# A change to a kernel

A Trainium2 kernel in Tile. Each change is traced through the code before it is run; then its result is given, and at the end why.

## The inputs

From the reference program:

~~~python
D_MODEL = 1024
BATCH = 1
SEQ = 256
DEPTH = 2
HEAD_DIM = 64
QBLK = 128
SPARSE_QCHUNK = 32
NEG_INF = -1e30
EPS = 1e-6
NSA_HEADS = 4
CMP_BLOCK = 32
CMP_STRIDE = 16
CMP_HIDDEN = 256
SEL_BLOCK = 64
SEL_TOPK = 8
NSA_WINDOW = 512
FORCE_BONUS = 1e4
SWA_HEADS = 4
SWA_KV_HEADS = 2
SWA_WINDOW = 128
MOBA_HEADS = 4
MOBA_BLOCK = 256
MOBA_TOPK = 3
MLA_HEADS = 4
MLA_Q_RANK = 384
MLA_KV_RANK = 128
MLA_NOPE = 64
MLA_ROPE = 32
MLA_V = 64
ROPE_THETA = 10000.0
N_BRANCH = 4
BRANCH_WIDTH = 256
N_GROUPS = 4
EXPERTS_PER_GROUP = 8
N_EXPERTS = N_GROUPS * EXPERTS_PER_GROUP
TOPK_IN_GROUP = 2
D_EXPERT = 256
MOE_BLOCK = 128
QK_NSA_Q = 0
QK_NSA_KC = 1
QK_NSA_KS = 2
QK_NSA_KW = 3
QK_SWA_Q = 4
QK_SWA_K = 5
QK_MOBA_Q = 6
QK_MOBA_K = 7
QK_MLA_Q = 8
QK_MLA_K = 9
N_QK = 10
D_IN = sum(IN_SIZES)
kernel_name = 'hybrid_nsa_swa_moba_mla_hmoe_trunk'
_drawn_inputs = setup_inputs
def setup_inputs(seed: int = 0) -> dict:
    key = jax.random.key(seed)
    ks = jax.random.split(key, 24)
    f32 = jnp.float32
    L = DEPTH
    D = D_MODEL
    def nrm(k, shape, fan_in, s=1.0):
        return (s * fan_in ** -0.5) * jax.random.normal(k, shape, f32)
    def gain(k, shape):
        return 1.0 + 0.05 * jax.random.normal(k, shape, f32)
    return {
        'x': jax.random.normal(ks[0], (BATCH, SEQ, D), f32),
        'c': jax.random.normal(ks[1], (BATCH, D), f32),
        'w_ada': nrm(ks[2], (L, D, 6 * D), D, 0.5),
        'b_ada': 0.02 * jax.random.normal(ks[3], (L, 6 * D), f32),
        'norm_gain': gain(ks[4], (L, 2, D)),
        'w_in': nrm(ks[5], (L, D, D_IN), D),
        'qk_gain': gain(ks[6], (L, N_QK, HEAD_DIM)),
        'cmp_pe': 0.02 * jax.random.normal(ks[7], (L, 2, CMP_BLOCK, HEAD_DIM), f32),
        'cmp_w1': nrm(ks[8], (L, 2, CMP_BLOCK * HEAD_DIM, CMP_HIDDEN), CMP_BLOCK * HEAD_DIM),
        'cmp_w2': nrm(ks[9], (L, 2, CMP_HIDDEN, HEAD_DIM), CMP_HIDDEN),
        'swa_sinks': jax.random.normal(ks[10], (L, SWA_HEADS), f32),
        'lat_gain_q': gain(ks[11], (L, MLA_Q_RANK)),
        'lat_gain_kv': gain(ks[12], (L, MLA_KV_RANK)),
        'rope_gain': gain(ks[13], (L, 2, MLA_ROPE)),
        'w_uq': nrm(ks[14], (L, MLA_Q_RANK, MLA_HEADS * (MLA_NOPE + MLA_ROPE)), MLA_Q_RANK),
        'w_ukv': nrm(ks[15], (L, MLA_KV_RANK, MLA_HEADS * (MLA_NOPE + MLA_V)), MLA_KV_RANK),
        'w_branch': nrm(ks[16], (L, N_BRANCH, BRANCH_WIDTH, D), BRANCH_WIDTH),
        'w_out': nrm(ks[17], (L, D, D), D),
        'w_coarse': nrm(ks[18], (L, D, N_GROUPS), D),
        'b_coarse': 0.01 * jax.random.normal(ks[19], (L, N_GROUPS), f32),
        'w_fine': nrm(ks[20], (L, D, N_EXPERTS), D),
        'b_fine': 0.01 * jax.random.normal(ks[21], (L, N_EXPERTS), f32),
        'w13': nrm(ks[22], (L, N_EXPERTS, D, 2 * D_EXPERT), D),
        'w2': nrm(ks[23], (L, N_EXPERTS, D_EXPERT, D), D_EXPERT),
    }
def setup_inputs(seed=0):
    import zlib
    import numpy as np
    out = dict(_drawn_inputs(seed))
    spreads = {}
    factors = {'qk_gain': 5.55,
     'cmp_pe': 8.0,
     'swa_sinks': 14.029,
     'lat_gain_q': 8.0,
     'lat_gain_kv': 6.852,
     'rope_gain': 7.624,
     'b_coarse': 7.047,
     'b_fine': 8.0}
    for name, (base, spread) in spreads.items():
        noise = np.random.default_rng([zlib.crc32(name.encode()), seed]).standard_normal(out[name].shape)
        drawn = base * np.exp(spread * noise) if base else spread * noise
        out[name] = jnp.asarray(drawn.astype(out[name].dtype))
    for name, factor in factors.items():
        out[name] = (out[name] * factor).astype(out[name].dtype)
    return out
~~~

## The kernel

This version passes the check below. Parts that the changes do not touch are left out, as marked.

~~~python
import math
from contextlib import ExitStack
import concourse.bass as bass
import concourse.tile as tile
from concourse import mybir
from concourse.bass import ds
from concourse._compat import with_exitstack
FT = mybir.dt.float32
FR = mybir.dt.float32r
BF = mybir.dt.bfloat16
I32 = mybir.dt.int32
U32 = mybir.dt.uint32
AF = mybir.ActivationFunctionType
OP = mybir.AluOpType
AX = mybir.AxisListType
S, D, DEPTH = 256, 1024, 2
KT = D // 128
# ... lines 18 to 26 left out
C_ID, C_DM, C_DW, C_MK, C_CM, C_VIS, C_COS, C_SIN, C_IOTA, C_EI, C_SL, C_TRI, C_N = (
# ... lines 28 to 95 left out
            sbuf = all(a.tensor.name[:2] not in ("at", "mm") for a in [out] + ins)
# ... lines 97 to 131 left out
def kernel_body(ctx, tc, x_in, c_in, w_ada, b_ada, norm_gain, w_in, qk_gain, cmp_pe, cmp_w1, cmp_w2,
# ... lines 133 to 136 left out
    V, A, G, T = (Engine(M, e, g) for e, g in zip("VAGP", (nc.vector, nc.scalar, nc.gpsimd, nc.tensor)))
    SL = _slopes()
    cst = ctx.enter_context(tc.tile_pool(name="cst", bufs=1))
    sb = ctx.enter_context(tc.tile_pool(name="sb", bufs=1))
    ps = ctx.enter_context(tc.tile_pool(name="ps", bufs=1, space=bass.MemoryType.PSUM))
# ... lines 142 to 145 left out
    def T_(tag, shape, dt=FT):
        t = sb.tile(shape, dt, name=tag, tag=tag, bufs=TAGS[tag])
        M.tile(tag, TAGS[tag], t.tensor.name)
        return t
    def pg(shape, dt=FT):
        return T_("pg", shape, dt)
    def at(shape, dt=FT):
        t = ps.tile(shape, dt, name="at", tag="at", bufs=4)
        M.tile("at", 4, t.tensor.name)
        return t
    def mmb():
        t = ps.tile([128, 512], FT, name="mm", tag="mm", bufs=4)
        M.tile("mm", 4, t.tensor.name)
        return t
    plan, tiles, free = [], {}, {"ring": NRING, "pg": 0}
# ... lines 161 to 204 left out
    def plan_key(key):
# ... lines 206 to 218 left out
        elif kind == "mla":
            unit(key, (0, 1152, 384, dap(w_uq, l * 384 * 384, [[384, 128], [128 * 384, 3], [1, 384]])),
                 (1152, 1664, None, dap(w_ukv, l * 128 * 512, [[512, 128], [1, 512]])))
        elif kind == "br":
            unit(key, (0, 2048, 1024, dap(w_branch, (l * 4 + key[2]) * 256 * D, [[D, 128], [128 * D, 2], [1, D]])))
        elif kind == "out":
            _, _, n, hf = key
            unit(key, (0, 2048, 512, dap(w_out, (l * D + hf * 512) * D + n * 512, [[D, 128], [128 * D, 4], [1, 512]])))
        elif kind == "w13":
            _, _, e, hf = key
            two(key, 512, w13, ((l * NE + e) * D + hf * 512) * 512, 512)
        else:
            _, _, e, k = key
            unit(key, (0, 1024, None, dap(w2, ((l * NE + e) * DE + k * 128) * D, [[D, 128], [1, D]])), tag="pg")
    x = cst.tile([128, 2, D], FT, name="x")
    K = cst.tile([128, C_TRI], FT, name="K")
# ... lines 235 to 238 left out
    def load_rows(l, eng):
        t = prow[l] = T_("smb", [R_N, 128])
        eng.dma_start(t[R_NORM:R_NORM + 16], dap(norm_gain, l * 2 * D, [[128, 16], [1, 128]]))
# ... lines 242 to 249 left out
        for i in range(2):
            eng.dma_start(t[R_B + 16 * i:R_B + 16 * i + 16], dap(b_ada, (6 * l + 3 * i) * D, [[128, 16], [1, 128]]))
    def load_weights(l):
        wr[l] = T_("wr", [128, KT, 40])
        G.memset(wr[l][:, :, 4:8], 0.0)
        nc.sync.dma_start(wr[l][:, :, 0:4], dap(w_coarse, l * D * 4, [[4, 128], [512, KT], [1, 4]]))
        nc.sync.dma_start(wr[l][:, :, 8:40], dap(w_fine, l * D * 32, [[32, 128], [4096, KT], [1, 32]]))
# ... lines 257 to 260 left out
    def load_rest():
        for l in range(DEPTH):
            t = cst.tile([128, 2, 32], FT, name=f"rgain{l}")
            nc.sync.dma_start(t, dap(rope_gain, l * 64, [[0, 128], [32, 2], [1, 32]]))
            rgain.append(t)
            t = cst.tile([128, 4], FT, name=f"sink{l}")
            nc.sync.dma_start(t, dap(swa_sinks, l * 4, [[0, 128], [1, 4]]))
            sink.append(t)
            yield
        for l in range(DEPTH):
# ... lines 271 to 274 left out
            rb.append(t)
# ... lines 276 to 279 left out
    ID = K[:, C_ID:C_ID + 128]
    one = cst.tile([128, 1], FT, name="one")
    V.memset(one, 1.0)
    ones = one.to_broadcast([128, 128])
    prm, prs, mlg, nsink = [], [], [], []
    def params(l):
        p = mmb()[:, 0:R_N]
        T.transpose(p, prow[l], ID[0:R_N, 0:R_N])
        t = cst.tile([128, R_N], FT, name=f"prm{l}")
        V.tensor_copy(t, p)
        prm.append(t)
# ... lines 291 to 294 left out
        mlg.append(m)
    def slopes(l):
        s = cst.tile([128, 6], FT, name=f"prs{l}")
        for b, r in enumerate((0, 4, 6)):
            V.tensor_tensor(s[:, 2 * b:2 * b + 2], K[:, C_SL + 2 * b:C_SL + 2 * b + 2],
                            prm[l][:, R_QK + r:R_QK + r + 1].to_broadcast([128, 2]), op=OP.mult)
        prs.append(s)
    def sinks(l):
        n = cst.tile([128, 4], FT, name=f"nsink{l}")
        V.tensor_scalar(n, sink[l], -1.0, None, op0=OP.mult)
        nsink.append(n)
    def sm(n):
        return T_("sm", [128, n])
    def rsqrt(ss, n, inv, eng=None):
        v, y, t, u = sm(n), sm(n), sm(n), sm(n)
# ... lines 310 to 316 left out
        if E is V:
# ... lines 318 to 329 left out
    cs = cst.tile([128, KT], FT, name="cs")
    def silu_c():
        c = at([128, 8])
        T.transpose(c, crow, ID[0:8, 0:8])
        th, u = sm(8), sm(8)
        A.activation(th, c, AF.Tanh, scale=0.5)
        V.scalar_tensor_tensor(u, th, 1.0, c, op0=OP.add, op1=OP.mult)
        V.tensor_scalar(cs, u, 0.5, None, op0=OP.mult)
    MOD = {}
    strips = cst.tile([128, 2], FT, name="strips")
    V.tensor_tensor(strips, ID[:, 0:64:32], ID[:, 64:128:32], op=OP.add)
    four = cst.tile([128, 1], FT, name="four")
    V.tensor_tensor(four, strips[:, 0:1], strips[:, 1:2], op=OP.add)
    PART = ("sh1", "sc1", "g1", "sh2", "sc2", "g2")
    def put(l, part, src):
        m = cst.tile([128, 8], FT, name=f"mod{l}{part}")
        r = R_B + 8 * (part if part < 2 else part - 1)
        V.tensor_tensor(m, src, prm[l][:, r:r + 8], op=OP.add)
        MOD[l, PART[part]] = m
        if part in (1, 4):
            i = part // 4
# ... lines 351 to 361 stand in the diff
            if k == 0:
                st["p"] = mmb()
                if part == 5:
                    t = pg([128, D])
                    G.dma_start(t[0:1], dap(b_ada, (6 * l + part) * D, [[D, 1], [1, D]]))
                    MOD[l, "g2"] = t
            for j in range(4):
                kt = 2 * k + j // 2
                T.matmul(st["p"][32 * j:32 * j + 32], cs[:, kt:kt + 1].to_broadcast([128, 32]),
                         piece(("ada", l, part, k), 512 * j, 512), start=k == 0, stop=k == 3 and (part < 5 or j > 1))
            done(("ada", l, part, k))
            if part == 5 and k == 3:
                for n in range(2):
                    T.matmul(st["p"][32 * n:32 * n + 32], one[0:1].to_broadcast([1, 32]),
                             MOD[l, "g2"][0:1, 512 * n:512 * n + 512], start=False, stop=True)
        def evac():
# ... lines 378 to 389 stand in the diff
            A.activation(MOD[l, "g2"][:, 512 * n:512 * n + 512], p, AF.Copy)
        u = [(None, lambda k=k: mm(k), ("ada", l, part, k), 0.9) for k in range(4)]
        u.append((None, evac, None, 0))
        return u + ([(None, lambda n=n: rows(n), None, 0) for n in range(2)] if part == 5 else [(None, cols, None, 0)])
    def ada_v(l, part):
        st = {}
        def mul(k, i):
            if k == i == 0:
                st["a"] = GT[l] if part == 2 else pg([128, D])
            w = piece(("ada", l, part, k), 1024 * i, 1024)
            a, c = st["a"], cs[:, 2 * k + i:2 * k + i + 1]
            if k == i == 0 and part != 2:
# ... lines 402 to 404 left out
            if i == 1:
                done(("ada", l, part, k))
        def sums():
            p = mmb()
            for n in range(2):
                T.matmul(p[64 * n:64 * n + 64], one.to_broadcast([128, 64]), st["a"][:, 512 * n:512 * n + 512], start=True,
                         stop=True)
# ... lines 412 to 421 stand in the diff
                a = st["a"][:, 512 * n:512 * n + 512]
                T.matmul(p, ones, a, start=True, stop=True)
                A.activation(a, p, AF.Copy, scale=0.5)
            MOD[l, "g1"] = st["a"]
        u = [(None, lambda k=k, i=i: mul(k, i), ("ada", l, part, k), 0) for k in range(4) for i in range(2)]
        return u + [(None, f, None, 0) for f in ((rows,) if part == 2 else (sums, cols))]
    GT = {}
    def gate_tile(l):
        GT[l] = pg([128, D])
        G.memset(GT[l], 0.0)
        G.dma_start(GT[l][0:1], dap(b_ada, (6 * l + 2) * D, [[D, 1], [1, D]]))
    def router_bias(l):
        r = T_("smb", [128, 40])
        def products():
            t = T_("gt", [128, KT, 40])
            V.tensor_tensor(t, wr[l], MOD[l, "sh2"][:, :, None].to_broadcast([128, KT, 40]), op=OP.mult)
            V.tensor_reduce(r, t.rearrange("p k e -> p e k"), axis=AX.X, op=OP.add)
        def total():
            p = at([128, 40])
# ... lines 441 to 444 left out
    def square_sum(ss, t, n, eng_in):
        j = T_("gt", [128, 512])
        A.activation(j[:, 0:eng_in.shape[1]], eng_in, AF.Square, accum_out=ss[:, 2 * n + t:2 * n + t + 1])
    def rstd_of(ss, eng=None):
        s2 = sm(2)
        V.tensor_reduce(s2, ss.rearrange("p (s t) -> p t s", t=2), axis=AX.X, op=OP.add)
        return rsqrt(s2, 2, 1.0 / D, eng or V)
    def transpose_bank(src, q):
        p = at([128, 2, 256])
        for i in range(2):
            for t in range(2):
                kt = 2 * q + i
                T.transpose(p[:, i, 128 * t:128 * t + 128], src[t][:, 128 * kt:128 * kt + 128], ID)
        return p
    XT = {}
    def norms(l):
        if l == 0:
            H["ss"] = sm(4)
            for n in range(2):
                for t in range(2):
                    square_sum(H["ss"], t, n, x[:, t, 512 * n:512 * n + 512])
                turn(n)
        XT["rs"] = rstd_of(H["ss"], G if l else V)
        XT["d"] = T_("gt", [128, 2, 128])
        for t in range(2):
            V.tensor_scalar(XT["d"][:, t], ID, XT["rs"][:, t:t + 1], None, op0=OP.mult)
# ... lines 471 to 477 stand in the diff
            XT[q] = transpose_bank([x[:, 0], x[:, 1]], q)
    def split(hi, lo, src):
        A.activation(hi, src, AF.Copy)
        V.tensor_tensor(lo, src, hi, op=OP.subtract)
    H = {}
    def gemm_units(l, c, n, fin, h=("hh", "hl")):
        st = {}
# ... lines 485 to 490 left out
        def mm(k):
            if k == 0:
                st["p"] = [mmb(), mmb()]
            w = st.pop(k)
            hh, hl = (H[i][k // 4] for i in h)
            for i, (a, b) in enumerate(((hh, 0), (hl, 0), (hh, 1))):
                for t in range(2):
                    T.matmul(st["p"][t][:, :n], a[:, k % 4, 128 * t:128 * t + 128], w[:, b, :n],
                             start=k == 0 and i == 0, stop=k == KT - 1 and i == 2)
            if k == KT - 1:
                fin(st["p"])
        return [(lambda k=k: spl(k), lambda k=k: mm(k), ("in", l, c, k // 4), 0, lambda M, k=k: M.ready[st[k].tensor.name])
                for k in range(KT)]
    R, VV, GL = {}, {}, {}
    def chunk_fin(c):
        def f(p):
            def cp(dst, src):
                A.activation(dst, src, AF.Copy)
            if 0 < c < 4:
                R[c] = pg([128, 2, 512])
            for t in range(2):
# ... lines 512 to 519 left out
                elif c == 2:
# ... lines 521 to 523 left out
                elif c == 3:
                    cp(R[c][:, t, 0:256], q[:, 0:256])
                    cp(VV["C"][:, t], q[:, 256:512])
                elif c == 4:
# ... lines 528 to 536 left out
    def first_fin(p):
        H["c0"] = p
    def shift_row(l):
        p = mmb()
        for k in range(KT):
            j = k % 4
            w = tiles[("in", l, 0, k // 4)][:, j * 512:j * 512 + 512]
# ... lines 544 to 563 stand in the diff
        a = MOD[l, "A1"][:, kt:kt + 1]
        A.activation(hi, XT[kt // 2][:, kt % 2], AF.Copy, scale=a)
        V.scalar_tensor_tensor(lo, XT[kt // 2][:, kt % 2], a, hi, op0=OP.mult, op1=OP.subtract)
    def normed(l, kt):
        a, b = MOD[l, "A1"][:, kt:kt + 1], MOD[l, "sh1"][:, kt:kt + 1]
        g = T_("gt", [128, 256])
# ... lines 570 to 576 stand in the diff
        def fin(p):
            st["t"] = []
            for t in range(2):
                g = T_("gt", [128, 512])
                A.activation(g, p[t], AF.Tanh, scale=0.5)
                st["t"].append(g)
        def spl(k):
            w = tiles[("br", l, b)][:, k * D + 512 * h:k * D + 512 * h + 512]
# ... lines 585 to 588 left out
        def proj(k):
            if k == 0:
                st["p"] = [mmb(), mmb()]
            w, o = st.pop(k), OT[b]
            for i, (a, c) in enumerate(((0, 0), (1, 0), (0, 1))):
# ... lines 594 to 609 left out
    def out_units(l):
        st = {"w": {}}
# ... lines 612 to 626 left out
        def mm(f, k, c0, c1):
            if f == 0 and k == 0:
                st["acc", c0] = [mmb()[:, 0:c1 - c0], mmb()[:, 0:c1 - c0]]
            w = st["w"].pop((f, k, c0))[:, :, 0:c1 - c0]
            hi, lo = st["m", f]
            for j, (a, b) in enumerate(((hi, 0), (lo, 0), (hi, 1))):
# ... lines 633 to 643 left out
    def prep(raw, n, groups):
# ... lines 645 to 649 left out
        ss = sm(2 * n)
# ... lines 651 to 655 left out
        for col, heads, copies, dst in groups:
            h0 = col // 64
            for t in range(2):
                o = xn[:, t, dst:dst + 64 * heads * copies].rearrange("p (h c d) -> p h c d", c=copies, d=64)
                i = r4[:, t, h0:h0 + heads, None, :].to_broadcast([128, heads, copies, 64])
                s = y[:, t, h0:h0 + heads, None, None].to_broadcast([128, heads, copies, 64])
# ... lines 662 to 664 left out
    def pairs(xn, col, n, dst, gain):
        p = at([128, 2, 256])
        for i in range(n):
            for t in range(2):
                T.transpose(p[:, i, 128 * t:128 * t + 128], xn[:, t, col + 128 * i:col + 128 * i + 128], ID)
# ... lines 670 to 674 left out
    def scores(qf, kf, i):
        p = [at([128, 384]) for _ in range(2)]
# ... lines 677 to 681 left out
    def biased(p, i, slopes, table):
        s = pg([128, 2, 384])
        tab = K[:, table:table + 256]
        m = sm(4)
        m3 = m.rearrange("p (t e) -> p t e", t=2)
        for e in range(2):
            c = -1.0 if slopes is None else slopes[2 * i + e]
            V.tensor_tensor_reduce(s[:, e, 0:128], p[e][:, 0:128], tab[:, 128:256], c, BIG, OP.add, OP.min, m3[:, 0, e:e + 1])
            V.tensor_tensor_reduce(s[:, e, 128:384], p[e][:, 128:384], tab, c, BIG, OP.add, OP.min, m3[:, 1, e:e + 1])
        return s, m3
    def exps(s, m3, i, sinks):
        su = sm(4)
        su3 = su.rearrange("p (t e) -> p t e", t=2)
        es = None
        if sinks is not None:
            V.tensor_tensor(m3, m3, sinks[1][:, None, 2 * i:2 * i + 2].to_broadcast([128, 2, 2]), op=OP.min)
            es = sm(4)
            G.tensor_tensor(es.rearrange("p (t e) -> p t e", t=2), m3,
                            sinks[0][:, None, 2 * i:2 * i + 2].to_broadcast([128, 2, 2]), op=OP.add)
        for e in range(2):
            A.activation(s[:, e, 0:128], s[:, e, 0:128], AF.Exp, bias=m3[:, 0, e:e + 1], scale=-1.0,
                         accum_out=su3[:, 0, e:e + 1])
            A.activation(s[:, e, 128:384], s[:, e, 128:384], AF.Exp, bias=m3[:, 1, e:e + 1], scale=-1.0,
                         accum_out=su3[:, 1, e:e + 1])
        if es is not None:
# ... lines 707 to 809 left out
        G.tensor_tensor(oa, oa, ob, op=OP.add)
# ... lines 811 to 817 left out
    def compressed(l, kT2, qT, gg, oa):
# ... lines 819 to 839 left out
        page = pg([128, 1024])
# ... lines 841 to 844 left out
        A.activation(th, hid, AF.Tanh, scale=0.5)
        yield
        V.scalar_tensor_tensor(th, th, 1.0, hid, op0=OP.add, op1=OP.mult)
# ... lines 848 to 903 left out
        V.tensor_tensor(s, s, bc(m), op=OP.subtract)
# ... lines 905 to 915 left out
        V.tensor_tensor(s, s, bc(rcc), op=OP.mult)
# ... lines 917 to 966 left out
    def g_mla(l):
# ... lines 968 to 971 left out
        ss = sm(6)
# ... lines 973 to 990 left out
        for i in range(2):
            p = at([128, 2, 256])
            for j in range(2):
                for t in range(2):
                    c = 256 * i + 128 * j
                    T.transpose(p[:, j, 128 * t:128 * t + 128], xn[:, t, c:c + 128], ID)
# ... lines 997 to 1004 left out
        for t in range(2):
            p = at([128, 384])
            for k in range(3):
                T.matmul(p, cT[:, k, 128 * t:128 * t + 128], w[:, 384 * k:384 * k + 384], start=k == 0, stop=k == 2)
            p2 = at([128, 512])
            T.matmul(p2, cT[:, 3, 128 * t:128 * t + 128], w[:, 1152:1664], start=True, stop=True)
            A.activation(q[:, t], p, AF.Copy)
            A.activation(kv[:, t], p2, AF.Copy)
# ... lines 1013 to 1018 left out
        ss = sm(24)
# ... lines 1020 to 1034 left out
        V.tensor_tensor(rot[:, :, 0:4], q4[:, :, :, 64:96], y[:, 1, :, :, None].to_broadcast([128, 2, 4, 32]),
                        op=OP.mult)
        for t in range(2):
            G.tensor_tensor(rot[:, t, 0:4], rot[:, t, 0:4], rgain[l][:, 0, None, :].to_broadcast([128, 4, 32]),
                            op=OP.mult)
            G.tensor_tensor(rot[:, t, 4], rot[:, t, 4], rgain[l][:, 1], op=OP.mult)
        V.tensor_tensor(f[0][:, :, :, 0:64], q4[:, :, :, 0:64], y[:, 0, :, :, None].to_broadcast([128, 2, 4, 64]),
                        op=OP.mult)
        V.tensor_tensor(f[1][:, :, :, 0:64], kv4[:, :, :, 0:64], y[:, 2, :, :, None].to_broadcast([128, 2, 4, 64]),
                        op=OP.mult)
        yield
        for t in range(2):
            co = K[:, C_COS + 16 * t:C_COS + 16 * t + 16][:, None, :].to_broadcast([128, 5, 16])
            si = K[:, C_SIN + 16 * t:C_SIN + 16 * t + 16][:, None, :].to_broadcast([128, 5, 16])
# ... lines 1049 to 1055 left out
        V.tensor_tensor(ro[:, :, :, 0:16], ro[:, :, :, 0:16], tm[:, :, :, 0:16], op=OP.subtract)
        V.tensor_tensor(ro[:, :, :, 16:32], ro[:, :, :, 16:32], tm[:, :, :, 16:32], op=OP.add)
        V.tensor_copy(f[0][:, :, :, 64:96], ro[:, :, 0:4])
        V.tensor_copy(f[1][:, :, :, 64:96], ro[:, :, 4:5].to_broadcast([128, 2, 4, 32]))
        yield 1
        qk = []
        for i in range(2):
            for hp in range(2):
                p = at([96, 2, 256])
                for j in range(2):
                    for t in range(2):
                        T.transpose(p[:, j, 128 * t:128 * t + 128], f[i][:, t, 2 * hp + j], ID)
                if hp == 0:
                    qk.append(pg([96, 4, 256]))
                V.tensor_scalar(qk[i][:, 2 * hp:2 * hp + 2], p, mlg[l][0:96, i:i + 1], None, op0=OP.mult)
                yield 1
        yield from attend(lambda h: qk[0][:, h], lambda h: qk[1][:, h],
                          lambda h, k: kv4[:, k, h, 64:128], None, C_MK, turned(3))
    AHEAD = 4
    MARG = 0.2
# ... lines 1076 to 1083 stand in the diff
    ORDER = "c1 c2 c3 c4 c5 g10 g11 p10 p11 g00 g01 p00 p01 g20 g21 p20 p21 g30 g31 p30 p31"
    BRANCHES = [int(o[1]) for o in ORDER.split() if o[0] == "p" and o[2] == "1"]
    PRE = {1: ada_pe(1, 4)}
    ON_PE = ((0, 3), (1, 3), (1, 0))
    def ada(l, part):
        return (ada_pe if (l, part) in ON_PE else ada_v)(l, part)
    def fill_list(l):
# ... lines 1091 to 1100 left out
        for o in ORDER.split():
            if o[0] == "c":
                base += gemm_units(l, int(o[1]), CH[int(o[1])][1], chunk_fin(int(o[1])))
            elif o[0] == "g":
# ... lines 1105 to 1116 left out
        if l == 0:
            rest = load_rest()
            side = [(None, lambda: load_weights(0), None, 0)]
            side += [(None, lambda: next(rest, None), None, 0)] * 8
# ... lines 1121 to 1126 left out
        side = [(len(first) + int(every * (i + 1)), x_) for i, x_ in enumerate(side)]
# ... lines 1128 to 1131 left out
        for i, x_ in enumerate(base):
            keys.append(x_[2])
            keys += extra.get(i, [])
            while n < len(side) and i + 1 >= side[n][0]:
                keys.append(side[n][1][2])
                n += 1
        keys += [x_[1][2] for x_ in side[n:]] + [x_[2] for x_ in out]
        return base + out, side, len(base) + 6, keys
    P1 = 2
# ... lines 1141 to 1147 stand in the diff
    fills = [fill_list(l) for l in range(DEPTH)]
    def plan_all():
        seen = set()
        def add(key):
            if key is not None and key not in seen:
                seen.add(key)
                plan_key(key)
# ... lines 1155 to 1169 left out
            for p in range(NE // 2):
                for hf in range(2):
                    for e in range(2):
                        add(("w13", l, 2 * p + e, hf))
                for k in range(2):
                    for e in range(2):
                        add(("w2", l, 2 * p + e, k))
# ... lines 1177 to 1184 stand in the diff
                        break
                    s[0]()
                    pos["out"] += 1
                pos["s"] += 1
        def step():
            m = fill[pos["m"]]
            m[1]()
            if m[0] is not None and m[0] != "need":
                pos["out"] -= 1
            pos["m"] += 1
            pos["s"] = max(pos["s"], pos["m"])
        def when():
            if pos["m"] >= limit and pos["side"] < len(side) or pos["m"] >= len(fill):
                return None
            m = fill[pos["m"]]
            if m[0] == "need":
                return 0.0 if m[1]() else None
            if m[0] is None:
                return 0.0 if (m[2] is None or m[2] in tiles) and held[0] <= 3 else None
            return m[4](M) if pos["s"] > pos["m"] else None
        def aside(force):
            if pos["side"] == len(side):
                return False
            at_, u = side[pos["side"]]
            if u[2] is not None and u[2] not in tiles or held[0] > 3:
                return False
            if not force:
                busy, now = M.t["V"] - M.t["P"], M.t["P"]
                if pos["due"] > now or pos["m"] < at_ - (EARLY if busy < VIDLE else 0) or busy > VBUSY and pos["m"] < at_ + LATE:
# ... lines 1214 to 1216 left out
            pos["due"] = max(pos["due"], M.last + MARG)
            pos["side"] += 1
# ... lines 1219 to 1221 left out
        OT.clear()
        if l:
            load_weights(l)
        M.reset()
        for i, t in enumerate(t for key, t in tiles.items() if key[0] != "w2"):
            M.t["D"] = M.ready[t.tensor.name] = LOADED[l][1] * max(0.0, i - LOADED[l][0])
        for i in ("uh", "ul"):
# ... lines 1229 to 1238 stand in the diff
        else:
            A.dma_start(K[:, 128:], consts[:, 128:C_TRI])
# ... lines 1241 to 1247 stand in the diff
            elif c == "r":
                norm_row()
            elif c == "w":
                shift_row(l)
            elif c == "b":
# ... lines 1253 to 1260 stand in the diff
                step()
            for c in acts.get(j, ""):
                act(c)
        H["mixed"] = [pg([128, D]) for _ in range(2)]
        for i in ("kN", "kw", "c"):
            H.pop(i, None)
        def chain(*gens):
# ... lines 1268 to 1271 left out
        while pos["m"] < len(fill) or streams:
            splits()
            now, w = M.t["P"], when()
            ready = []
            for i, st in enumerate(streams):
                if st[1] + held[0] <= 4:
                    ready.append((max(st[0], M.room("at", 4, st[1])), i, st))
            due, _, st = min(ready) if ready else (0.0, 0, None)
            if st and (w is None or due <= max(now, w)):
# ... lines 1281 to 1283 left out
                r = next(st[2], "end")
                if r == "end":
                    streams.remove(st)
                    up = st[3]
                    if up:
                        up[2] -= 1
                        up[3] = max(up[3], st[0])
                        if not up[2]:
                            streams.append([up[3], 0, up[0], up[1]])
# ... lines 1293 to 1295 left out
                elif isinstance(r, list):
                    streams.remove(st)
                    up = [st[2], st[3], len(r), 0.0]
                    for g in r:
                        streams.append([st[0], 2, g, up])
                elif r == -1:
# ... lines 1302 to 1305 left out
            elif w is None:
                if not aside(True):
                    assert False, (fill[pos["m"]], streams, side[pos["side"]:pos["side"] + 1], held)
            elif not aside(False):
# ... lines 1310 to 1315 left out
    def residual1(l, c0, c1, acc):
        if c0 == 0:
            H["ss"] = sm(6)
        for t in range(2):
            m = T_("gt", [128, 512])[:, 0:c1 - c0]
# ... lines 1321 to 1324 left out
    def router_part(l, q):
        if q == 0:
            H["h2"] = [pg([128, 4, 256]) for _ in range(2)]
            H["lg"] = [at([128, 40]), at([128, 40])]
        a, h2 = MOD[l, "A2"], H["h2"][q // 2]
        p = transpose_bank([x[:, 0], x[:, 1]], q)
        for i in range(2):
            kt = 2 * q + i
            if q != 1:
                A.activation(h2[:, kt % 4], p[:, i], AF.Copy, scale=a[:, kt:kt + 1])
            else:
                V.tensor_scalar(h2[:, kt % 4], p[:, i], a[:, kt:kt + 1], None, op0=OP.mult)
        def mm():
            for k in (2 * q, 2 * q + 1):
                for t in range(2):
                    T.matmul(H["lg"][t], h2[:, k % 4, 128 * t:128 * t + 128], wr[l][:, k], start=k == 0, stop=k == KT - 1)
# ... lines 1341 to 1347 left out
    all1 = one_b.to_broadcast([128, 128])
    def route(l, rs, lo):
        L = T_("smb", [128, 2, 40])
        for t in range(2):
            V.scalar_tensor_tensor(L[:, t], H["lg"][t], rs[:, t:t + 1], MOD[l, "rb"], op0=OP.mult, op1=OP.add)
# ... lines 1353 to 1359 left out
        mc, ic, gi = T_("sm", [128, 2, 8]), T_("sm", [128, 2, 8], U32), sm(2)
        top(L[:, :, 0:8], mc, ic)
        V.tensor_copy(gi, ic[:, :, 0])
        ng = T_("sm", [128, 2, 4])
        V.tensor_tensor(ng, ei[:, None, 0:4].to_broadcast([128, 2, 4]), gi[:, :, None].to_broadcast([128, 2, 4]),
# ... lines 1365 to 1367 left out
        V.scalar_tensor_tensor(lm4, ng[:, :, :, None].to_broadcast([128, 2, 4, 8]), -1e30, lf, op0=OP.mult, op1=OP.add)
        m2, i2, fi = T_("sm", [128, 2, 8]), T_("sm", [128, 2, 8], U32), sm(4)
# ... lines 1370 to 1373 left out
        V.tensor_tensor(o12, ei[:, None, None, :].to_broadcast([128, 2, 2, 32]),
                        fi3[:, :, :, None].to_broadcast([128, 2, 2, 32]), op=OP.is_equal)
        oh = T_("smb", [128, 2, 32], BF)
        V.tensor_tensor(oh, o12[:, :, 0], o12[:, :, 1], op=OP.add)
        p, tot = at([128, 2, 32]), at([128, 32])
# ... lines 1379 to 1383 left out
        lo(0)
        ec, e2, den, w1 = T_("sm", [128, 2, 4]), sm(2), sm(2), sm(4)
        G.tensor_tensor(ec, L[:, :, 0:4], mc[:, :, 0:1].to_broadcast([128, 2, 4]), op=OP.subtract)
        G.tensor_tensor(e2, m2[:, :, 1], m2[:, :, 0], op=OP.subtract)
        A.activation(ec, ec, AF.Exp)
        A.activation(e2, e2, AF.Exp)
        V.scalar_tensor_tensor(rk, p, 1.0, oh, op0=OP.add, op1=OP.mult)
        V.tensor_scalar(rk, rk, -1.0, None, op0=OP.add)
        cm = sm(16)
        V.tensor_reduce(cm[0:1], tot[0:1].rearrange("p (a b) -> p a b", b=2), axis=AX.X, op=OP.max)
        def further():
            nr = sm(17)
# ... lines 1396 to 1411 left out
    def selection(rks, n):
        page = pg([128, 1024], FR)
# ... lines 1414 to 1435 left out
    def gather_bank(l, sel, n, q, xg, eng):
        m = 64 * n
        p = at([128, 2, m])
        for i in range(2):
            kt = 2 * q + i
# ... lines 1441 to 1446 left out
        for i in range(2):
            kt = 2 * q + i
# ... lines 1449 to 1469 left out
        V.scalar_tensor_tensor(g, p, w, gate, op0=OP.mult, op1=OP.mult)
# ... lines 1471 to 1479 left out
    def more_rounds(l):
        tot = nc.values_load(NRt[0:1, 16:17], min_val=0, max_val=3)
        with tc.If(tot > 0):
            with tc.For_i(0, NE // 2) as pi:
# ... lines 1484 to 1488 left out
                with tc.For_i(0, rounds):
# ... lines 1490 to 1497 left out
                    for k in range(KT):
                        for e in range(2):
                            t = T_("gt", [128, 512])
                            G.dma_start(t, w13[l, ds(2 * pi + e, 1), 128 * k:128 * k + 128, :]
                                              .rearrange("a p n -> p (a n)"))
                            T.matmul(p[64 * e:64 * e + 64], xg[k // 4][:, k % 4, 64 * e:64 * e + 64], t, start=k == 0,
                                     stop=k == KT - 1)
                    gT = hidden_t(swiglu(p))
                    for n in range(2):
                        p = at([128, 512])
                        for k in range(2):
                            for e in range(2):
                                t = T_("gt", [128, 512])
# ... lines 1511 to 1515 left out
                        for t in range(2):
                            p = at([128, 512])
# ... lines 1518 to 1520 left out
    def experts(l):
        units = ada_pe(l, 5)
        def filler(n):
            for _ in range(n):
                units.pop(0)[1]()
        filler(1)
        mm = router_part(l, 3)
        rs = rstd_of(H["ss"])
        for i in ("hh", "hl"):
            H[i] = [pg([128, D], FR) for _ in range(2)]
        def lo(q):
            for t in range(2):
                c = slice(256 * q, 256 * q + 256)
                V.scalar_tensor_tensor(H["hl"][t][:, c], x[:, t, c], rs[:, t:t + 1], H["hh"][t][:, c], op0=OP.mult,
                                       op1=OP.subtract)
        for h in range(2):
            for t in range(2):
                c = slice(512 * h, 512 * h + 512)
                A.activation(H["hh"][t][:, c], x[:, t, c], AF.Copy, scale=rs[:, t:t + 1])
        mm()
        filler(4)
        for t in range(2):
            n = T_("gt", [128, 512])
            A.activation(n, x[:, t, 512:], AF.Copy, scale=rs[:, t:t + 1])
            G.tensor_tensor(H["hl"][t][:, 512:], n, H["hh"][t][:, 512:], op=OP.subtract)
        further, weights = route(l, rs, lo)
# ... lines 1547 to 1557 left out
        def first(p):
            q, i = divmod(p, 2)
            h = at([128, 512])
            for k in range(KT):
                for e in range(2):
                    w = piece(("w13", l, 2 * p + e, k // 4), (k % 4) * 512, 512)
                    c = 128 * i + 64 * e
                    T.matmul(h[64 * e:64 * e + 64], XG[q][k // 4][:, k % 4, c:c + 64], w,
                             start=k == 0, stop=k == KT - 1)
# ... lines 1567 to 1570 left out
        def second(p, gT):
            ys = []
            for n in range(2):
                y = at([128, 512])
# ... lines 1575 to 1579 left out
                ys.append(weighted(y, SW[p // 2][:, p % 2:p % 2 + 1], MOD[l, "g2"][:, 512 * n:512 * n + 512]))
# ... lines 1581 to 1587 left out
        lo(1)
# ... lines 1589 to 1592 left out
        acc = [[mmb(), mmb()], [mmb(), mmb()]]
        ys = None
        for p in range(NP):
# ... lines 1596 to 1611 left out
            elif nxt:
# ... lines 1613 to 1617 left out
        H["ss"] = sm(4)
        for n in range(2):
            for t in range(2):
                add_to_x(t, n, acc[t][n])
                c = 512 * n
                if last:
                    nc.sync.dma_start(dap(out, t * 128 * D + c, [[D, 128], [1, 512]]), x[:, t, c:c + 512])
                else:
                    square_sum(H["ss"], t, n, x[:, t, c:c + 512])
            if not last:
                turn(n)
    plan_all()
    rows = load_rows(0, nc.sync)
    free["ring"] -= NRING
    for i in range(NRING):
        free["ring"] += 1
# ... lines 1634 to 1649 stand in the diff
_INS = ['x', 'c', 'w_ada', 'b_ada', 'norm_gain', 'w_in', 'qk_gain', 'cmp_pe', 'cmp_w1', 'cmp_w2', 'swa_sinks',
        'lat_gain_q', 'lat_gain_kv', 'rope_gain', 'w_uq', 'w_ukv', 'w_branch', 'w_out', 'w_coarse', 'b_coarse',
        'w_fine', 'b_fine', 'w13', 'w2']
_OUT = ((1, S, D), 'float32')
def kernel(**inputs):
    import numpy as _np
# ... lines 1656 to 1661 left out
    for name in _INS:
        a = _np.ascontiguousarray(inputs[name])
        arrays[f"in_{name}_dram"] = a
        args.append(nc.dram_tensor(f"in_{name}_dram", a.shape, _mybir.dt.from_np(a.dtype), kind="ExternalInput").ap())
    k = shape_constants()
    arrays["in_consts_dram"] = k
    args.append(nc.dram_tensor("in_consts_dram", k.shape, _mybir.dt.from_np(k.dtype), kind="ExternalInput").ap())
    args.append(nc.dram_tensor("out_0_dram", _OUT[0], _mybir.dt.from_np(_np.dtype(_OUT[1])),
# ... lines 1670 to 1674 left out
~~~

## The check

Each version is built for the chip and then run in the instruction-level simulator with its race detector on. The run must end, and the outputs must be finite and agree with the reference within bounds. A version can fail by a data race, a semaphore race, a deadlock, NaN or inf, wrong values, a read of memory that it has not written, or a refusal by the build. The simulator fills memory that was never written with NaN and refuses most reads of bytes that still belong to an earlier tile. Tile gives a tile its slot at its first write; tiles of one tag take their slots in the order in which the code first writes them, while other ready work may be reordered; a deadlock over slots is found when the kernel is built.

## Change 1, to the kernel above

~~~diff
--- before.py
+++ after.py
@@ -351,11 +351,11 @@
             a = cst.tile([128, 8], FT, name=f"A{i}{l}")
             V.scalar_tensor_tensor(a, m, 1.0, prm[l][:, R_NORM + 8 * i:R_NORM + 8 * i + 8], op0=OP.add, op1=OP.mult)
             MOD[l, f"A{i + 1}"] = a
-    def strip_columns(r, p=None):
-        p = at([128, 4, 128]) if p is None else p.rearrange("p (b c) -> p b c", b=4)
+    def strip_columns(r, rows, p=None):
+        p = at([128, 2, 4]) if p is None else p[:, 0:8].rearrange("p (j b) -> p j b", j=2)
         for b in range(4):
-            T.transpose(p[:, b], r[:, 128 * b:128 * b + 128], ID)
-        return p
+            T.matmul(p[:, :, b], r[:, 128 * b:128 * b + 128], rows, start=True, stop=True)
+        return p.rearrange("p j b -> p (j b)")
     def ada_pe(l, part):
         st = {}
         def mm(k):
@@ -378,12 +378,7 @@
             st["r"] = T_("gt", [128, 512])
             A.activation(st["r"], st["p"], AF.Copy)
         def cols():
-            p = strip_columns(st["r"], mmb() if l == 0 and part < 2 else None)
-            m = sm(8)
-            m3 = m.rearrange("p (j b) -> p b j", j=2)
-            V.tensor_copy(m3, p[:, :, 0:64:32])
-            V.tensor_tensor(m3, m3, p[:, :, 64:128:32], op=OP.add)
-            put(l, part, m)
+            put(l, part, strip_columns(st["r"], strips, mmb() if l == 0 and part < 2 else None))
         def rows(n):
             p = at([128, 512])
             T.matmul(p, strips[:, n:n + 1].to_broadcast([128, 128]), st["r"], start=True, stop=True)
@@ -412,10 +407,7 @@
             st["r"] = T_("gt", [128, 512])
             A.activation(st["r"], p, AF.Copy)
         def cols():
-            p = strip_columns(st["r"])
-            m = sm(8)
-            V.tensor_copy(m.rearrange("p (j b) -> p b j", j=2), p[:, :, 0:128:64])
-            put(l, part, m)
+            put(l, part, strip_columns(st["r"], ID[:, 0:128:64]))
         def rows():
             for n in range(2):
                 p = at([128, 512])
@@ -471,7 +463,8 @@
     def norm_row():
         p = mmb()
         T.matmul(p[:, 0:256], ones, XT["d"].rearrange("p t c -> p (t c)"), start=True, stop=True)
-        XT["r"] = T_("gt", [128, 256])
+        XT["page"] = pg([128, D])
+        XT["r"] = XT["page"][:, 0:256]
         A.activation(XT["r"], p[:, 0:256], AF.Copy)
     def turn(n):
         for q in (2 * n, 2 * n + 1):
@@ -544,20 +537,22 @@
             T.matmul(p[32 * j:32 * j + 32], MOD[l, "sh1"][:, k:k + 1].to_broadcast([128, 32]), w, start=k < 4, stop=k > 3)
             if l == 0 and j == 3:
                 done(("in", l, 0, k // 4))
-        H["sr"] = T_("gt", [128, 512])
-        A.activation(H["sr"], p, AF.Copy)
+        r = T_("gt", [128, 512])
+        A.activation(r, p, AF.Copy)
+        XT["sr"] = r
     def shift_rows():
         p = mmb()
-        T.matmul(p, four[:, 0:1].to_broadcast([128, 128]), H["sr"], start=True, stop=True)
-        A.activation(H["sr"], p, AF.Copy)
+        T.matmul(p, four[:, 0:1].to_broadcast([128, 128]), XT["sr"], start=True, stop=True)
+        XT["sr"] = XT["page"][:, 512:1024]
+        A.activation(XT["sr"], p, AF.Copy)
     def first_end():
         r, v = pg([128, 2, 512]), pg([128, 2, 512])
         R[0] = r
         VV["A"], VV["B"], VV["C"] = v[:, :, 0:128], v[:, :, 128:256], v[:, :, 256:512]
         for t in range(2):
             q, rs = H["c0"][t], XT["rs"][:, t:t + 1]
-            V.scalar_tensor_tensor(r[:, t, 0:448], q[:, 0:448], rs, H["sr"][:, 0:448], op0=OP.mult, op1=OP.add)
-            V.scalar_tensor_tensor(v[:, t, 0:64], q[:, 448:512], rs, H["sr"][:, 448:512], op0=OP.mult, op1=OP.add)
+            V.scalar_tensor_tensor(r[:, t, 0:448], q[:, 0:448], rs, XT["sr"][:, 0:448], op0=OP.mult, op1=OP.add)
+            V.scalar_tensor_tensor(v[:, t, 0:64], q[:, 448:512], rs, XT["sr"][:, 448:512], op0=OP.mult, op1=OP.add)
         R["have", 0] = True
     def unnormed(l, kt):
         hi, lo = (H[i][kt // 4][:, kt % 4] for i in ("uh", "ul"))
@@ -570,7 +565,13 @@
         hi, lo = (H[i][kt // 4][:, kt % 4] for i in ("hh", "hl"))
         V.scalar_tensor_tensor(g, XT[kt // 2][:, kt % 2], a, XT["r"], op0=OP.mult, op1=OP.mult)
         A.activation(hi, g, AF.Identity, bias=b)
-        V.scalar_tensor_tensor(lo, g, b, hi, op0=OP.add, op1=OP.subtract)
+        def rest():
+            if kt in ON_POOL:
+                G.tensor_scalar(g, g, b, None, op0=OP.add)
+                G.tensor_tensor(lo, g, hi, op=OP.subtract)
+            else:
+                V.scalar_tensor_tensor(lo, g, b, hi, op0=OP.add, op1=OP.subtract)
+        return rest
     OT = {}
     def gate_units(l, b, h):
         st = {}
@@ -1076,8 +1077,8 @@
     EARLY, LATE = 8, 8
     VIDLE, VBUSY = 0.5, 4.0
     LOADED = ((0.8, 2.6), (3, 2.9))
-    A0 = {1: "a", 3: "a", 5: "a", 7: "aaa", 8: "0w1b2e34567"}
-    A1 = {2: "r", 3: "0", 4: "b12", 5: "34", 6: "56", 7: "7", 8: "e"}
+    A0 = {1: "a", 3: "a", 5: "a", 7: "aaa", 8: "01w.2.be3.4.5.6.7.."}
+    A1 = {2: "r", 3: "01.", 4: "b2.3.", 5: "4.5.", 6: "6.7..", 8: "e"}
     FILL = 1
     STREAMS = "n sb m"
     held = [0]
@@ -1141,7 +1142,8 @@
     P2 = 2
     P3 = 4
     P4 = 4
-    SPL_AT = (4, 0)
+    SPL_AT = (1, 1)
+    ON_POOL = ()
     XAT = 3
     XRING = 2
     CMP_AT, MLA_AT = 12, 60
@@ -1177,8 +1179,8 @@
     def mixers(l):
         fill, side, limit, _ = fills[l]
         pos = {"s": 0, "m": 0, "out": 0, "side": 0, "due": 0.0}
-        def splits():
-            while pos["s"] < len(fill) and pos["out"] < AHEAD:
+        def splits(most=AHEAD):
+            while pos["s"] < len(fill) and pos["out"] < min(most, AHEAD):
                 s = fill[pos["s"]]
                 if s[0] not in (None, "need"):
                     if s[2] not in tiles:
@@ -1229,10 +1231,9 @@
             H[i] = [pg([128, 4, 256], FR) for _ in range(2)]
         if l:
             shift_row(l)
-        for kt in range(KT):
+        for i, kt in enumerate((0, 2, 1, 3, 4, 6, 5, 7)):
             unnormed(l, kt)
-            if kt == SPL_AT[l]:
-                splits()
+            splits(i + 1 - SPL_AT[l])
         if l:
             norms(l)
             acts = dict(A1)
@@ -1241,7 +1242,7 @@
             acts = dict(A0)
         for i in ("hh", "hl"):
             H[i] = [pg([128, 4, 256], FR) for _ in range(2)]
-        ada0 = ada_pe(0, 0)
+        ada0, late = ada_pe(0, 0), []
         def act(c):
             if c == "a":
                 ada0.pop(0)[1]()
@@ -1253,8 +1254,10 @@
                 shift_rows()
             elif c == "e":
                 first_end()
+            elif c == ".":
+                late.pop(0)()
             else:
-                normed(l, int(c))
+                late.append(normed(l, int(c)))
         for j in range(KT + 1):
             if j < KT:
                 splits()
@@ -1634,16 +1637,17 @@
         advance()
         if i == XRING:
             nc.sync.dma_start(x, dap(x_in, 0, [[D, 128], [128 * D, 2], [1, D]]))
-        elif i:
+        if i:
+            next(rows, None)
             next(rows, None)
     silu_c()
     for k, u in enumerate(ada_pe(0, 1)):
         if k == XAT:
             norms(0)
-            norm_row()
         if k == 4:
             params(0)
         u[1]()
+    norm_row()
     for l in range(DEPTH):
         mixers(l)
         experts(l)
~~~

### Trace

1. Hunks in order.
- `strip_columns(r, rows, p)`: four transposes become four N=2 matmuls into PSUM `[128,2,4]` (tag `at`, or 8 columns of an `mm` bank).
- `ada_pe.cols` and `ada_v.cols`: the `sm` staging tile goes; `put` reads PSUM.
- `norm_row`: `XT["r"]` moves from `gt` to half of a new `pg` page.
- `shift_row`, `shift_rows`, `first_end`: `H["sr"]` becomes `XT["sr"]`, first in `gt`, then in columns 512:1024 of the page.
- `normed`: the `lo` half becomes a returned closure.
- `A0`, `A1`: dots run closures. `SPL_AT`, `ON_POOL`, and the `most` argument of `splits`.
- `mixers`: new order of `unnormed`, splits interleaved; `late` list.
- Prologue: two `next(rows, None)` per trip; `norm_row` after the ada loop.

2. Do the matmuls give the old values? `T.matmul(p[:, :, b], r[:, 128*b:128*b+128], rows)` gives p[c,j] = sum over k of r[k,128b+c]·rows[k,j]. `strips` is ID columns 0,32 plus columns 64,96, so column 0 is e0+e64 and column 1 is e32+e96. The old code took transposed columns 0,32 and added 64,96: the same sums. In `ada_v`, `ID[:, 0:128:64]` is e0, e64, the old `0:128:64`. The old `m` had index j*4+b through `"p (j b) -> p b j"`; the new view flattens `[2,4]` to j*4+b. Check b=3, j=1: element 7 both ways. Order agrees.

3. Could a product with zero meet NaN? The check would fail if any row of `r` were unwritten. In `ada_pe`, j = 0..3 write partitions 32j..32j+31 over 512 columns, with `start=k == 0`, so all 128 are written and then copied. In `ada_v.sums`, n = 0,1 write 64 partitions each. All 128 rows are finite.

4. Do four `start=True` matmuls in one bank spoil each other? b=0 writes columns 0 and 4, b=1 columns 1 and 5, b=3 columns 3 and 7. Each later start clears bits across the bank. The Trainium skill's PSUM page says only bits are cleared and unwritten bytes keep their data; nothing accumulates afterwards, since each group is one matmul. Strided output is slow, not wrong. The eight columns stand.

5. Operand legality. Stationary `r` slice is fp32 `[128,128]`, moving operand `[128,2]` in SBUF with partitions on dim 0; output fp32 in PSUM. `put` does `V.tensor_tensor(m, src, prm...)`: one PSUM input and one SBUF input, and the PSUM page's limit for VectorE is one tensor input from PSUM. `m` is a `cst` tile. With p from `mmb()`, `p[:, 0:8]` splits and rejoins contiguously. For part 1 at l=0, `params(0)` runs at k == 4, `cols` at k == 5, so `prm` exists. `strips` is defined above the first call.

6. Does `norm_row` after the loop break anything? `norms(0)` runs at k=3 and writes `XT["d"]` in `gt`; `evac` at k=4 takes another `gt` tile; then `norm_row` reads `XT["d"]`. Two live at once, while the old code had `d`, the long-lived `XT["r"]` and `r`. `XT[0..3]` hold all four `at` slots, but `cols` for l=0, part 1 takes `mmb()`, and so does `norm_row`. No `at` request falls here.

7. `mm` slots at l=0, j=8: two are held by `H["c0"]`. `ada0` units have finished (1+1+1+3 = 6 acts for 4 mm, evac, cols). `shift_row` and `shift_rows` each take one bank, read by an activation straight after. Two free slots suffice.

8. `normed` closures: do counts and order match? A0[8] = `01w.2.be3.4.5.6.7..`: trips: 0, 1 append; `w`; dot pops 0; 2; dot pops 1; b, e; 3, dot pops 2; ... 7, dot pops 6; last dot pops 7. Eight appends, eight pops, never empty. A1: `01.` one, `b2.3.` two, `4.5.` two, `6.7..` three: eight again. `g, b, hi, lo, kt` are locals of each call, so no late binding. `ON_POOL = ()` leaves the V branch alone, and it computes the old expression on the same bytes. Readers of `hh`/`hl` are chunk units after c0, which come after the loop.

9. Could `gt` lock up? In l=0: g0, g1 and the `shift_row` tile are live before rest(0). The old sequence held `XT["r"]`, g0 and sr at `w` as well, three too. Rest(0) needs no new `gt` slot, only V and `hl`, and does not depend on the `shift_row` tile. In l=1: `r` from `shift_row`, `d` (dead after `r` act), g0, g1; the old had `r`, `XT["r"]`, and g. No tighter cycle appears.

10. Who writes `XT["page"]` and `XT["sr"]` before their reads? l=0: page in `norm_row` before `mixers`; `w` sets `XT["sr"]`, `b` reads it and writes page columns 512:1024, `e` reads them. l=1: `shift_row(1)` before the acts sets `XT["sr"]`, `r` at j=2 makes a new page, `b` at j=4, `e` at j=8. Columns 0:256 are read by `normed` and were written by `A.activation(XT["r"], ...)`. Columns 256:512 are never read. The halves do not overlap.

11. Is there a slot for the extra `pg` page? Among those live near it are `uh`/`ul` 4, `hh`/`hl` 4, the page, then `r`, `v` in `first_end`, plus gate pages. At l=0, `first_end` comes after all eight c0 steps, so `uh`/`ul` are past their last read. The page's own release needs only `first_end` and the `normed` acts, none of which waits on a tile allocated after the loop. At l=1, `e` comes after steps too. `TAGS["pg"]` and the `w2` prefetch budget are left out, so a total cannot be formed; the printed lines show no cycle.

12. `splits(i + 1 - SPL_AT[l])` with (1,1): bounds 0,1,2,...,7 capped to 4 by `min(most, AHEAD)`. Bound 0 makes the loop false at once; the outstanding count never exceeds 4, as before. The order (0,2,1,3,4,6,5,7) covers all eight `kt`, each writing its own `kt % 4` slice; at l=0 `A1` exists from `ada_pe(0,1)`.

13. Prologue: `next(rows, None)` is called more often than before and tolerates exhaustion, so the rows are loaded no later. `x` is still loaded at i == XRING, before `norms(0)`.

14. Forecast. No fault was followed to its end. The riskiest new access is the PSUM read in `put` of columns filled by four separate starts, closed by `start=True, stop=True` on disjoint columns whose data survives. What remains open is the count of `pg` slots with one more page, which would show as a deadlock at build. A pass is expected.

Verdict before the run: it passes the check (chance of passing: 82 in 100).

### Result

The version passed the check.

## Why change 1 passed

A near version deadlocked:

~~~text
DeadlockException: Deadlock detected!
Tile at_202 (needed by I-203, InstMatmult from kernel.py::129) is waiting for a slot of tag 'at' (without tag= or offset=, a tile's tag is its name) of pool 'ps' (bufs=4); all of that tag's slots are held by at_143, at_148, at_157, at_162.
Tile ring_274 (needed by I-275, InstDMACopy from kernel.py::182) is waiting for a slot of tag 'ring' (without tag= or offset=, a tile's tag is its name) of pool 'sb' (bufs=8); all of that tag's slots are held by ring_104, ring_106, ring_108, ring_110, ring_124, ring_130, ring_136, ring_190.
If the tiles on a line above must be live at the same time, raise bufs= for their tag or give some of them another tag.
[cut]
~~~

From that version to this one (the hunks that bear on the fault; 3 others are left out):

~~~diff
--- before.py
+++ after.py
@@ -352,6 +352,6 @@
             V.scalar_tensor_tensor(a, m, 1.0, prm[l][:, R_NORM + 8 * i:R_NORM + 8 * i + 8], op0=OP.add, op1=OP.mult)
             MOD[l, f"A{i + 1}"] = a
-    def strip_columns(r, rows):
-        p = at([128, 2, 4])
+    def strip_columns(r, rows, p=None):
+        p = at([128, 2, 4]) if p is None else p[:, 0:8].rearrange("p (j b) -> p j b", j=2)
         for b in range(4):
             T.matmul(p[:, :, b], r[:, 128 * b:128 * b + 128], rows, start=True, stop=True)
@@ -379,5 +379,5 @@
             A.activation(st["r"], st["p"], AF.Copy)
         def cols():
-            put(l, part, strip_columns(st["r"], strips))
+            put(l, part, strip_columns(st["r"], strips, mmb() if l == 0 and part < 2 else None))
         def rows(n):
             p = at([128, 512])
~~~

The easiest place to break was `cols` for l=0, part 1. `norms(0)` runs at `k == XAT`, with `XAT = 3`, and its `turn` calls fill `XT[0]` to `XT[3]`: four `at` tiles against `bufs=4`. They are last read by `unnormed` and `normed` inside `mixers`. `unnormed` also needs `MOD[l, "A1"]`, which `put` makes from the result of `cols`. So `cols` may not wait for an `at` slot: the slots free only after its own result exists.

The line that keeps it right is `strip_columns(st["r"], strips, mmb() if l == 0 and part < 2 else None)`, with the `p=None` parameter, which puts this output in an `mm` bank. The near version's `p = at([128, 2, 4])` had no such way out. Its message shows a matmul, I-203, waiting for `at_202` while `at_143`, `at_148`, `at_157`, `at_162` hold every slot; these are likely the four `XT` tiles. The `ring` wait is likely a consequence, with weight loads stuck behind stalled readers. The kernel before the change had the same `mmb()` choice.

The deciding rule is the slot count in the code (`bufs=4`) and in the message. Moving `XT["r"]` and `XT["sr"]` to a page does not touch the tag the message names first.

On a chip. No chip run of this version is shown, and a pass in the simulator leaves that open.

The trace in hindsight. Step 6 decided it: "`cols` for l=0, part 1 takes `mmb()`" while `XT[0..3]` fill the four `at` slots. Step 14 instead ranked the four separate starts as the riskiest access; the near run points to the slot.

Step 9 is false in "The old sequence held `XT["r"]`, g0 and sr at `w` as well, three too": the old `normed(0)` issued its last read of `g` before `w`, so two were needed there; three came at `1`. Step 6's old trio "`d`, the long-lived `XT["r"]` and `r`" was never needed at once: `d` is last read in `norm_row`, before `r`, so two.

Step 1 is false in "half of a new `pg` page": `XT["page"][:, 0:256]` is a quarter of the page's 1024 columns. Step 10's "halves" are likewise columns 0:256 and 512:1024; that they do not overlap is true.

Step 11 rested on the left-out `TAGS["pg"]`; the pass settles that the extra page fits.

To carry over. When a helper's PSUM output moves between tags, count the tiles of that tag still live at each call, and check whether their last readers need the helper's own result.
